# A change to a kernel

A Trainium2 kernel in raw Bass. Each change is traced through the code before it is run; then its result is given, and at the end why.

## The inputs

From the reference program:

~~~python
D_MODEL = 2048
BATCH = 1
SEQ = 512
DEPTH = 1
CHUNK = 64
N_PREV_CHUNKS = 8
BAND = N_PREV_CHUNKS + 1
REL_CLIP = 128
A_HEADS = 8
A_HEAD_DIM = 128
A_WIDTH = A_HEADS * A_HEAD_DIM
LRU_WIDTH = 512
LRU_BLOCKS = 8
LRU_BLOCK_DIM = LRU_WIDTH // LRU_BLOCKS
CONV_WIDTH = 4
LRU_C = 8.0
N_MEM = 256
C_HEADS = 4
C_HEAD_DIM = 128
C_WIDTH = C_HEADS * C_HEAD_DIM
MIX_WIDTH = A_WIDTH + LRU_WIDTH + C_WIDTH
IN_WIDTH = 3 * A_WIDTH + 2 * LRU_WIDTH + C_WIDTH
N_BRANCHES = 3
PEER_HEADS = 8
N_KEYS = 128
N_EXPERTS = N_KEYS * N_KEYS
PEER_QDIM = 256
PEER_HALF = PEER_QDIM // 2
PEER_TOPK = 16
TOK_BLOCK = 128
EPS = 1e-6
NEG = -1e30
kernel_name = "hybrid_chunk_attn_rglru_memxattn_peer"
~~~

The reference program's inputs, by name, type and shape:

~~~text
x: float32 [1, 512, 2048]
mem: float32 [1, 256, 2048]
norm1_g: float32 [2048]
w_in: float32 [2048, 4608]
attn_q_norm_g: float32 [128]
attn_k_norm_g: float32 [128]
rel_bias: float32 [8, 257]
conv_w: float32 [4, 512]
conv_b: float32 [512]
lru_wa: float32 [8, 64, 64]
lru_ba: float32 [512]
lru_wx: float32 [8, 64, 64]
lru_bx: float32 [512]
lru_lambda: float32 [512]
mem_norm_g: float32 [2048]
w_mem_kv: float32 [2048, 1024]
xq_norm_g: float32 [128]
xk_norm_g: float32 [128]
w_gate: float32 [2048, 6144]
b_gate: float32 [6144]
w_branch: float32 [2048, 2048]
w_o: float32 [2048, 2048]
norm2_g: float32 [2048]
w_peer_q: float32 [2048, 2048]
peer_keys: float32 [8, 2, 128, 128]
peer_u: float32 [16384, 2048]
peer_v: float32 [16384, 2048]
~~~

## The kernel

This version passes the check below. Parts that the changes do not touch are left out, as marked.

~~~python
from contextlib import ExitStack
import concourse.bass as bass
import numpy as np
from concourse import mybir
F32 = mybir.dt.float32
U32 = mybir.dt.uint32
F32R = mybir.dt.float32r
ALU = mybir.AluOpType
ACT = mybir.ActivationFunctionType
AX_X = mybir.AxisListType.X
P = 128
D = 2048
KC = D // P
S = 512
TT = S // P
# ... lines 16 to 18 left out
HA = 8
HC = 4
# ... lines 21 to 45 left out
SLOTS = 4
T_MK = 0
T_MV = T_MK + HC
T_LRU = T_MV + 4
# ... lines 50 to 53 left out
T_MIX = T_QC + HC + LC
# ... lines 55 to 59 left out
S_MIX = T_MIX - T_LRU
# ... lines 61 to 77 left out
A_MIX, A_WO, A_PQ = 64, 16, 16
A_ALL = A_MIX + A_WO + A_PQ
A_GATES = A_MIX - 4
A_N = 4
RINGS = 16 * (T_LRU // SLOTS)
QUIET = 10
A_SLOTS = 6
# ... lines 85 to 95 left out
NH = HA + HC
ORDER = (0, 2, 1, 3)
FILLS = 4 * (HC + LC)
def fills():
    before, behind, n = [[] for _ in range(NH)], [[] for _ in range(NH)], 2
    for h in range(NH):
# ... lines 102 to 104 left out
        for _ in range(2 if h < 6 or h == NH - 1 else 1):
# ... lines 106 to 117 left out
    def loop(self, turn, per, first=0):
# ... lines 119 to 126 left out
    def wait(self, n=None):
        n = self.start + (self.n if n is None else n)
        self.eng.wait_ge(self.sem, n if self.turn is None else self.turn * self.per + n)
def hybrid_block(nc, x_t, mem_t, g1, g2, gmem, head_g, w_memk, w_memv, w_qk, w_lru_in, w_v, rel_rev,
                 lru_w, lru_vec, w_mix, b_gate, w_o, w_pq, keys, w_exp, u_rows, v_rows, out_t):
    ctx = ExitStack()
    with ctx:
# ... lines 134 to 152 left out
        MK, MV, TZ, Z = 18448, 19472, 20496, 22544
        base = -(-nc.sbuf_base // 64) * 64
        def place(name, kib, dims, dt=F32):
            return nc.alloc_sbuf_tensor_at(name, [P, *dims], dt, offset=base + int(kib * 1024))
        xT = place("xT", 0, [KC, S])
        hT = place("hT", 32, [KC, S])
        ring = [place(f"ring{i}", 64 + 8 * i, [16, P]) for i in range(SLOTS)]
        arena = place("arena", 96, [Z + 4096])
        p_hi = place("p_hi", 80, [16, P], F32R)
        p_lo = place("p_lo", 88, [16, P], F32R)
        norm_hi = place("norm_hi", 0, [KC, S], F32R)
        norm_lo = place("norm_lo", 32, [KC, S], F32R)
        rext = place("rext", 180.0625, [EXT])[0:HA, :]
        mix_hi_b = place("mix_hi_b", 160, [KC, TM], F32R)
        mix_hi_a = place("mix_hi_a", 190.5, [KC, P], F32R)
        mix_lo = [place("mix_lo_a", 96, [HA, S], F32R), place("mix_lo_b", 152, [LC, S], F32R),
                  place("mix_lo_c", 144, [HC, S], F32R)]
        w_hi = [place(f"w_hi{i}", 80 + 16 * i, [16, P], F32R) for i in range(2)]
        w_lo = [place(f"w_lo{i}", 88 + 16 * i, [16, P], F32R) for i in range(2)]
        h_hi = place("h_hi", 32, [KC, S], F32R)
        h_lo = place("h_lo", 112, [KC, TM], F32R)
        h_tok = place("h_tok", 32, [KC, S])[:, :, TM:]
        x_tok = place("x_tok", 182, [KC, P])
        g_acc = place("g_acc", 32, [KC, S])[:, :, TM:]
        x_acc2 = place("x_acc2", 182, [KC, P])
        ohA = [place("ohA", 0, [KC, S])[:, HT * i:HT * i + HT, TM:] for i in range(2)]
        row_at = (136, 140, 190.5, 194.5)
        ohB = [place(f"ohB{i}", row_at[i], [HT, P]) for i in range(4)]
        wt = [place(f"wt{i}", (144, 164.5)[i], [NKEYS, TB]) for i in range(2)]
        act_hi = [place("act_hi", 154, [JG, ND], F32R)[:, :, :], place("act_hi2", 32, [KC, S], F32R)[:, 0:JG, 0:TM]]
        act_lo = [place("act_lo", 144, [JG, ND], F32R)[:, :, :], place("act_lo2", 32, [KC, S], F32R)[:, JG:, 0:TM]]
        act_in = [place("act_in", 144, [JG, ND])[:, :, :], place("act_in2", 32, [KC, S])[:, JG:, 0:TM]]
        wg = [place("wg", 164, [NTB, JG * TB])[:, :, :], place("wg2", 112, [NTB, JG * TB])[:, :, :]]
        whole_row = [place(f"grow{i}", (136, 190.5, 174)[i], [KC, P]) for i in range(W_BUFS)]
        grow = [whole_row[i // 2][:, 8 * (i % 2):8 * (i % 2) + 8, :].rearrange("p a n -> p (a n)") for i in range(4)]
        g_both = place("g_both", 201.75, [PAIRS, 2], U32)
        g_w = place("g_w", 202.75, [PAIRS])
        g_dot = place("g_dot", 203.25, [PAIRS])
        g_twice = place("g_twice", 203.25, [PAIRS])
        g_more = place("g_more", 203.75, [PAIRS])
        g_act = place("g_act", 203.75, [PAIRS])
        g_one = place("g_one", 201, [PAIRS], U32)
        half_rows = [w.rearrange("r (a n) -> (r a) n", a=2) for w in (u_rows, v_rows)]
        gel = [place(f"gel{i}", 198.5 + 1.25 * i, [ND]) for i in range(2)]
        rst = [place(f"rst{i}", 201 + 0.375 * i, [3, TB]) for i in range(2)]
        x_h = place("x_h", 144, [D])
        x_of = place("x_of", 180.75, [PAIRS])
        x_wof = place("x_wof", 181.25, [PAIRS])
        x_idx = place("x_idx", 190.25, [NX])
        x_w = place("x_w", 204.75, [NX])
        x_one = place("x_one", 190, [NX], U32)
        x_dot = place("x_dot", 198.5, [NX])
# ... lines 205 to 213 stand in the diff
        x2_tok = place("x2_tok", 136, [D])
        x_a = place("x_a", 190.5, [KC, P])
        h_pre = place("h_pre", 190.5, [D])
        kys_a = place("kys_a", 190.5, [2 * PH, NKEYS])
        sq_tok = place("sq_tok", 184, [S])
        q_tok = place("q_tok", 184, [S])
        q_feat = place("q_feat", 186, [4, P])
        sc_a = place("sc_a", 136, [4, 4, NKEYS])
        cand_a = place("cand_a", 188.5, [2, TOPK, TOPK])
        pick_a = place("pick_a", 190.5, [2, 2 * TOPK, TOPK])
        route_a = place("route_a", 198.5, [3, PH, TOPK])
        sv_a = place("sv_a", 200, [2, 2, TOPK])
        si_a = place("si_a", 200.25, [2, 2, TOPK], U32)
        fpos_a = place("fpos_a", 200.5, [2, TOPK], U32)
        fa_a = place("fa_a", 200.625, [2 * TOPK], U32)
        fb_a = place("fb_a", 200.75, [2 * TOPK], U32)
        fv_a = place("fv_a", 200.875, [2, TOPK])
        top_a = place("top_a", 201, [PH])
        sum_a = place("sum_a", 201.0625, [PH])
        ss_a = place("ss_a", 201.125, [4])
        root_a = place("root_a", 201.1875, [2])
        def at(offset, *dims):
            n = int(np.prod(dims))
            v = arena[:, offset:offset + n]
            if len(dims) == 1:
                return v
            names = "abcd"[:len(dims)]
            return v.rearrange(f"p ({' '.join(names)}) -> p {' '.join(names)}", **dict(zip(names[1:], dims[1:])))
        memT = at(QM, KC, MEM)
        xsq = at(KV, KC, S)
        msq = at(QC, KC, MEM)
        qT = at(QM, HA, S)
        kT = at(KV, HA, S)
        vA = at(KV + 4096, TT, HA * DH)
        qkc = at(QC, HC, S)
        gl = at(GL, LC, S)
        xl = at(XL, LC, S + TAPS - 1)
        mk = at(MK, HC, MEM)
        mv = at(MV, MT, HC * DH)
        rt = [at(Z + 1024 * i, S) for i in range(2)]
        sq = [at(Z + 1024 * i + 512, S) for i in range(2)]
        lw = at(TZ, 2, LC, P)
        xc = at(KV + 4096, LC, S)
        rg = at(KV + 6144, LC, S)
        ig = at(XL, LC, S)
        la = at(Z + 2048, LC, S)
        lr = at(TZ + 1536, S)
        fill_sq = [place(f"fill_sq{i}", 199.0625 + 2 * i, [S]) for i in range(2)]
        tb = at(TZ, HA, 2 * P)
        s_at = [P * q * (q + 1) // 2 for q in range(TT + 1)]
        s_sb = [at(Z + s_at[TT] * e, s_at[TT]) for e in range(2)]
        pT = [at(Z + 2 * s_at[TT] + (0, 512, 896, 1152)[kt], (TT - kt) * P) for kt in range(TT)]
# ... lines 266 to 278 left out
        qp = at(GL, SLOTS, S)
        sc = at(XL, SLOTS, TG, NKEYS)
# ... lines 281 to 301 left out
        x_dram = nc.dram_tensor("x_tokens", [NX, D], F32).ap()
        x2_dram = nc.dram_tensor("x2_tokens", [P, D], F32).ap()
        gel_dram = nc.dram_tensor("gelus", [NKEYS, P, ND], F32).ap()
        slot_in = [sem(f"slot_in{i}") for i in range(SLOTS)]
# ... lines 306 to 315 left out
        quarter_hi, quarter_lo = sem("quarter_hi"), sem("quarter_lo")
# ... lines 317 to 328 left out
        class Attention:
            def __init__(self, n):
                self.staged_q = sem(f"{n}_staged_q")
                self.staged_v = sem(f"{n}_staged_v")
                self.scores = sem(f"{n}_scores")
                self.taken = sem(f"{n}_taken")
# ... lines 335 to 341 left out
        heads = Attention("heads")
# ... lines 343 to 372 left out
        a_high, a_low, a_done = sem("a_high"), sem("a_low"), sem("a_done")
        a_in = slot_in + [sem(f"a_in{i}") for i in range(SLOTS, A_SLOTS)]
        a_branch = sem("a_branch")
        a_diag, a_bias = sem("a_diag"), sem("a_bias")
        a_turned, a_moved, a_wo, a_root, a_pre = sem("a_turned"), sem("a_moved"), sem("a_wo"), sem("a_root"), sem("a_pre")
        a_q_turned, a_q_feat, acc_in = sem("a_q_turned"), sem("a_q_feat"), sem("acc_in")
        dve_step, pool_step = sem("dve_step"), sem("pool_step")
        def band_s(e, q):
            return s_sb[e][:, s_at[q]:s_at[q + 1]]
        def cross_s(e, q):
            return s_sb[e][:, MEM * q:MEM * (q + 1)]
        def head_place(t, k):
            return arena[:, bass.ds((4 * t + k) * S + (t // 4) * (QC - 2 * HA * S), S)]
        def landed(eng, tile):
            eng.wait_ge(slot_in[tile % SLOTS], 16 * (tile // SLOTS + 1))
        block = ctx.enter_context(nc.Block())
        @block.sync
        def _(sync):
            def load(tile, src):
                if tile >= SLOTS:
                    sync.wait_ge(tile_done, tile - SLOTS + 1)
                slot = ring[tile % SLOTS][:, :, :].rearrange("p a b -> p (a b)")
                sync.dma_start(slot, src).then_inc(slot_in[tile % SLOTS], 16)
            def row(w, n):
                return w[bass.ds(n, 1)].rearrange("a p n -> p (a n)")
            for q in range(4):
                sync.dma_start(memT[:, 4 * q:4 * q + 4, :], mem_t[:, 4 * q:4 * q + 4, :]).then_inc(mem_in[q], 16)
            load(0, w_memk[0])
            for q in range(4):
                if q == 2:
                    load(T_MK + 1, w_memk[1])
                sync.dma_start(xT[:, 4 * q:4 * q + 4, :], x_t[:, 4 * q:4 * q + 4, :]).then_inc(x_in[q], 16)
            for k in range(2, HC):
                load(T_MK + k, w_memk[k])
            for k in range(4):
                load(T_MV + k, w_memv[k])
            sync.wait_ge(zeroed, 2)
            for side in range(2):
                for half in range(2):
                    sl = slice(64 * half, 64 * half + 64)
                    sync.dma_start(lw[sl, side, :, sl], lru_w[side, half]).then_inc(lw_in, 16)
            def load_half(slot, src):
                sync.dma_start(ring[slot][:, :, :].rearrange("p a b -> p (a b)"), src).then_inc(pair_in[slot], 16)
            for k in range(2):
                sync.wait_ge(tile_done, T_MV + k + 1)
                load_half(k, w_lru_in[k])
            def load_pairs(w, split, first, turns):
                with sync.Fori(0, turns) as t:
                    for k in range(2):
                        sync.wait_ge(quarter_lo, 8 * t + 4 * (split + k + 1))
                        load_half(k, row(w, 2 * t + first + k))
            load_pairs(w_lru_in, 0, 2, LC // 2 - 1)
            load_pairs(w_qk, S_QK - 2, 0, N_QK // 2)
            load_pairs(w_v, S_V - 2, 0, 4)
# ... lines 427 to 458 stand in the diff
                load_half(k, w_o[k])
            sync.wait_ge(tile_done, T_WO - 1)
            for q in range(4):
                sync.dma_start(xT[:, 4 * q:4 * q + 4, 0:TM], x_t[:, 4 * q:4 * q + 4, 0:TM]).then_inc(x_in[q], 16)
            load_pairs(w_o, S_WO, 2, KC // 2 - 1)
            for m_slot in range(2):
                sync.wait_ge(quarter_lo, 4 * (S_WO + KC - 1 + m_slot))
                sync.dma_start(ring[m_slot][:, :, :].rearrange("p a b -> p (a b)"), w_pq[m_slot]).then_inc(raw_in[m_slot], 16)
            def load_tile(n, src, slot, number=None):
                sync.wait_ge(split_lo, n - 1 if number is None else number)
                sync.dma_start(ring[slot][:, :, :].rearrange("p a b -> p (a b)"), src).then_inc(raw_in[slot], 16)
            def load_expert(n, slot):
                e, first_v = n - E_R, n - R_TAIL
                if n < R_V:
                    at_row = 2 * JG * (e // JG) + e % JG
                elif n < R_TAIL:
                    at_row = 2 * JG * LAG + n - R_V
                else:
                    at_row = 2 * JG * (first_v // JG) + JG + first_v % JG
                load_tile(n, w_exp[at_row], slot, parts_split(n - 2))
            def store_gelu(e, b):
                sync.wait_ge(u_gelu, e + 1)
                sync.dma_start(gel_dram[bass.ds(e, 1)].rearrange("a p n -> p (a n)"), gel[b][:, :]).then_inc(gel_out[b], 16)
            def query_loads(t, first, last):
                for k in range(6):
                    if k == 0 and not first:
                        store_gelu(2 * t - 1, 1)
                    if k == 3:
                        store_gelu(2 * t, 0)
                    n, slot = 6 * t + k + 3, (k + 3) % 2
                    if k < 2:
                        load_tile(n, row(w_pq, 4 * t + k + 2), slot)
                    elif k == 2:
                        load_tile(n, row(w_exp, 2 * t + 1), slot)
                    elif last:
                        load_expert(n, slot)
                    elif k < 5:
                        load_tile(n, row(w_pq, 4 * t + k + 1), slot)
                    else:
                        load_tile(n, row(w_exp, 2 * t + 2), slot)
            load_tile(2, w_exp[0], 0)
            query_loads(0, True, False)
            with sync.Fori(1, PH // 2 - 1) as t:
                query_loads(t, False, False)
            query_loads(PH // 2 - 1, False, True)
            def store_and_load(n, b):
                store_gelu(n - E_R - 1, (b + 1) % 2)
                load_expert(n + 3, (b + 1) % 2)
            for j in range(N_U1):
                store_and_load(R_U1 + j, j % 2)
            def store_table(block, b):
                sync.wait_ge(tab_copied, min(8 * block + 8, TAB_PARTS))
                sync.dma_start(table_dram[bass.ds(block, 1)].rearrange("a p n -> p (a n)"),
# ... lines 512 to 520 left out
            def load_weights(g, a, pieces=range(W_PIECES)):
                blocks = NTB // W_PIECES
                for p in pieces:
                    of = slice(blocks * p, blocks * (p + 1))
# ... lines 525 to 581 left out
        def _(pool):
# ... lines 583 to 590 left out
            def low_part(slot, number):
                for q in range(4):
                    part = slice(4 * q, 4 * q + 4)
                    pool.wait_ge(quarter_hi, 4 * number + q + 1)
                    nc.gpsimd.tensor_tensor(p_lo[:, part, :], ring[slot][:, part, :], p_hi[:, part, :].bitcast(F32),
                                            ALU.subtract).then_inc(quarter_lo, 1)
# ... lines 597 to 606 left out
            def v_stage(h):
                if h < HA:
                    nc.gpsimd.tensor_copy(vs[h % 2], vA[:, :, h * DH:(h + 1) * DH]).then_inc(heads.staged_v, 1)
                else:
                    j = h - HA
                    nc.gpsimd.tensor_copy(vs[h % 2][:, 0:MT, :], mv[:, :, j * DH:(j + 1) * DH]).then_inc(heads.staged_v, 1)
            def fill_low(i):
                number, q = S_QC + 1 + i // 4, i % 4
                if number == S_MIX:
                    return
                part = slice(4 * q, 4 * q + 4)
                pool.wait_ge(quarter_hi, 4 * number + q + 1)
                nc.gpsimd.tensor_tensor(p_lo[:, part, :], ring[number % 2][:, part, :], p_hi[:, part, :].bitcast(F32),
                                        ALU.subtract).then_inc(quarter_lo, 1)
# ... lines 621 to 631 left out
            pool.wait_ge(heads.scores, TT)
            q_stage(2)
            fill_low(1)
            for h in range(NH):
                for i in FILL_BEHIND[h]:
                    fill_low(i)
                if h + 3 < NH:
                    if h + 1 < HA:
                        pool.wait_ge(heads.scores, TT * (h + 2))
                    else:
                        pool.wait_ge(heads.scores, TT * HA + TT * (h + 2 - HA))
                    q_stage(h + 3)
                if h + 2 < NH:
# ... lines 645 to 649 left out
                if h + 1 < NH:
# ... lines 651 to 664 left out
            for a in range(A_ALL):
                pool.wait_ge(a_high, 2 * a + 2)
                i = 3 * (a // 16) + (a % 16 - 6) // 4 + 2
                if a < A_MIX and a % 16 in (6, 10, 14) and i < 12:
                    bias_diagonal(i)
            def low_quarters(m):
                number = S_MIX + m
                pool.wait_ge(quarter_lo, 4 * number)
                for q in range(4):
                    part = slice(4 * q, 4 * q + 4)
                    pool.wait_ge(quarter_hi, 4 * number + q + 1)
                    nc.gpsimd.tensor_tensor(p_lo[:, part, :], ring[number % 2][:, part, :], p_hi[:, part, :].bitcast(F32),
                                            ALU.subtract).then_inc(quarter_lo, 1)
# ... lines 678 to 688 left out
            def low(n, b):
                pool.wait_ge(split_hi, n + 1)
                nc.gpsimd.tensor_tensor(w_lo[b][:, :, :], ring[b][:, :, :], w_hi[b][:, :, :].bitcast(F32),
# ... lines 692 to 694 left out
            for q in range(4):
                part = slice(4 * q, 4 * q + 4)
                nc.gpsimd.tensor_tensor(w_lo[0][:, part, :], ring[1][:, part, :], w_hi[0][:, part, :].bitcast(F32), ALU.subtract
                                        ).then_inc(second_lo if q < 3 else split_lo, 1)
            pool.wait_ge(third_hi, 1)
            nc.gpsimd.tensor_tensor(w_lo[0][:, 0:4, :], ring[0][:, 0:4, :], w_hi[0][:, 0:4, :].bitcast(F32), ALU.subtract
# ... lines 701 to 710 left out
            for k in range(NS):
                part, of = slice(NX * k, NX * k + NX), slice(NX * k, NX * k + NX)
# ... lines 713 to 737 left out
        def _(act_e):
# ... lines 739 to 741 left out
            for dst, src in ((vecs[:, 0:KC], g1), (vecs[:, KC:2 * KC], g2),
                             (hgain[:, :], head_g), (bgate[:, :], b_gate), (lvec[:, :, :], lru_vec)):
                act_e.dma_start(dst, src).then_inc(vec_in, 16)
# ... lines 745 to 752 left out
            for m in range(MT):
                ins = f(root[:, m:m + 1], bank[6 + m][:, 0:1], ACT.Sqrt, scale=1.0 / D, bias=eps[:, 0:1])
# ... lines 755 to 762 left out
            for k in range(HC):
# ... lines 764 to 773 left out
                if k == 1:
                    act_e.wait_ge(norm_ss, 3)
                    f(rtx, bank[6][:, :], ACT.Sqrt, scale=1.0 / D, bias=eps[:, 0:1]).then_inc(norm_rt, 1)
# ... lines 777 to 782 left out
            def high_part(slot, number, tiles, used, quarters=range(4)):
                act_e.wait_ge(pair_in[slot], 16 * tiles)
                for q in quarters:
# ... lines 786 to 789 left out
                    part = slice(4 * q, 4 * q + 4)
                    f(p_hi[:, part, :], ring[slot][:, part, :]).then_inc(quarter_hi, 1)
            act_e.wait_ge(tile_done, T_MV + 3)
            act_e.wait_ge(pair_in[0], 16)
            for q in range(4):
                f(p_hi[:, 4 * q:4 * q + 4, :], ring[0][:, 4 * q:4 * q + 4, :]).then_inc(quarter_hi, 1)
# ... lines 796 to 840 left out
            act_e.wait_ge(rel_moved, 32)
            act_e.dma_start(tb, bass.AP(rel_dram, P - 1, [[HA * EXT - 1, P], [EXT, HA], [1, 2 * P]])).then_inc(rel_moved, 16)
            for half in range(2):
                for n in range(3):
                    two_ahead(T_V + 4 * half + n)
                act_e.wait_ge(tile_done, T_V + 4 * half + 4)
                for m in range(TT):
                    f(vA[:, m, 512 * half:512 * half + 512], bank[4 * half + m][:, :]).then_inc(v_copied, 1)
                if half == 0:
                    two_ahead(T_V + 3)
            def exps(h):
                e = h % 2
                for i in range(TT):
                    if h < HA:
                        q = ORDER[i]
                        act_e.wait_ge(heads.shifted, TT * h + i + 1)
                        f(band_s(e, q), band_s(e, q), ACT.Exp, bias=nmax[:, e, q:q + 1],
                          accum_out=ssum[:, e, q:q + 1]).then_inc(heads.exped, 1)
                    else:
                        act_e.wait_ge(heads.shifted, TT * HA + TT * (h - HA) + (i + 1 if i < 2 else TT))
                        f(cross_s(e, i), cross_ps[i], ACT.Exp, bias=nmax[:, e, i:i + 1], scale=SCALE,
                          accum_out=ssum[:, e, i:i + 1]).then_inc(heads.exped, 1)
            def copies(h):
                if h <= HA:
                    act_e.wait_ge(heads.mixed, h)
                else:
                    act_e.wait_ge(heads.mixed, HA + h - HA)
                if h < HA:
                    for kt in range(TT):
                        act_e.wait_ge(heads.turned, TT * h + (TT if kt else 1))
                        f(pT[kt], t_ps[kt]).then_inc(heads.probsT, 1)
                else:
                    for kt in range(MT):
                        act_e.wait_ge(heads.turned, TT * HA + MT * (h - HA) + (MT if kt else 1))
                        f(pTc[kt], bank[4 + kt][:, :]).then_inc(heads.probsT, 1)
            def fill_high(i):
                number, k = S_QC + 1 + i // 4, i // 4
                if number < S_MIX:
                    high_part(number % 2, number, number // 2 + 1, T_LRU + number, (i % 4,))
                elif i % 4 == 3:
                    act_e.wait_ge(tile_done, T_MIX)
                if i % 4 == 3:
                    if 2 <= k < HC + 2:
                        act_e.wait_ge(qc_ok, k - 1)
                    elif k >= HC + 2:
                        act_e.wait_ge(gl_ok, k - HC - 1)
                    if k < HC:
                        f(qkc[:, k, :], fill_ps[k % 2]).then_inc(acc_copied, 1)
                        f(fill_sq[k % 2][:, :], fill_ps[k % 2], ACT.Square).then_inc(qc_sq, 1)
                    else:
                        f(fill_sq[k % 2][:, :], fill_ps[k % 2], ACT.Gelu_apprx_tanh).then_inc(gl_gelu, 1)
                if i % 4 == 2 and 1 <= k <= HC:
                    act_e.wait_ge(qc_ss, k)
# ... lines 894 to 907 stand in the diff
            for h in range(2):
                exps(h)
                fill_high(h)
            for h in range(NH):
                copies(h)
                if h == NH - 1:
                    a_high_part(0)
                for i in FILL_BEFORE[h]:
                    fill_high(i)
                if h + 2 < NH:
                    exps(h + 2)
                for i in FILL_BEHIND[h]:
                    fill_high(i)
            def four(b):
                return bank[b][:, :].rearrange("p (t j) -> p t j", t=4)
            def a_sigmoid(i):
                act_e.wait_ge(a_bias, i + 1)
                if i >= 3:
                    act_e.wait_ge(merged_ok, i // 3)
                f(sig_a[:, i % 3, :], bank[i % 3][:, :], ACT.Sigmoid).then_inc(gate_ok, 1)
            def a_merged_high(g):
                act_e.wait_ge(a_turned, g + 1)
                f(norm_hi[:, 4 * g:4 * g + 4, TM:], four((6, 7, 0, 5)[g])).then_inc(m_hi_ok, 1)
            def a_second(i):
                act_e.wait_ge(a_wo, i + 1)
                f(x2_tok[:, S * i:S * i + S], bank[1 + i][:, :]).then_inc(x2_ok, 1)
                f(sq_tok[:, :], bank[1 + i][:, :], ACT.Square, accum_out=ss_a[:, i:i + 1]).then_inc(x2_ok, 1)
            def a_queries(j):
                act_e.wait_ge(a_done, A_MIX + A_WO + 4 * j + 4)
                if j:
                    act_e.wait_ge(a_q_turned, j)
                f(q_tok[:, :], bank[1 + j % 2][:, :]).then_inc(pq_copied, 1)
            def a_queries_turned(j):
                act_e.wait_ge(a_q_turned, j + 1)
                if j:
                    act_e.wait_ge(pq_scores, j)
                f(q_feat[:, :, :], four(3)).then_inc(a_q_feat, 1)
            def a_score_copy(j):
                act_e.wait_ge(pq_scores, j + 1)
                if j == 0:
                    act_e.wait_ge(a_moved, 48)
                    act_e.wait_ge(a_pre, 2)
                f(sc_a[:, j, :, :], four(4)).then_inc(sc_copied, 1)
            def a_token_copy(g):
                act_e.wait_ge(tok_mm, g + 1)
                f(h_tok[:, 4 * g:4 * g + 4, :], four(6 + g % 2)).then_inc(tok_copied, 1)
            for a in range(A_ALL):
                if a:
                    a_high_part(a)
                if a < A_MIX + 2 and a >= 5 and (a - 2) % 4 == 3 and (a - 2) // 4 % 4 < 3:
                    a_sigmoid(3 * ((a - 2) // 16) + (a - 2) // 4 % 4)
                if a == A_GATES + 2:
                    for g in range(3):
                        a_merged_high(g)
                if a == A_MIX + 2:
                    a_merged_high(3)
                if a >= A_MIX + 5 and a <= A_MIX + 17 and (a - A_MIX - 5) % 4 == 0:
                    a_second((a - A_MIX - 5) // 4)
                if a == A_MIX + 17:
# ... lines 967 to 969 left out
                    f(root_a[:, 0:1], root_a[:, 1:2], ACT.Sqrt, scale=1.0 / D, bias=eps[:, 0:1]).then_inc(a_root, 1)
# ... lines 971 to 980 left out
            act_e.wait_ge(a_done, A_ALL)
            high_part(S_MIX % 2, S_MIX, S_MIX // 2 + 1, T_LRU + S_MIX)
# ... lines 983 to 988 left out
            act_e.wait_ge(a_low, 2 * A_ALL)
            branch_copies(0)
            def next_tile(c, b, quarters=range(4)):
                high_part((b + 1) % 2, 4 * c + S_MIX + b + 1, 2 * c + (S_MIX + b + 1) // 2 + 1, 4 * c + T_MIX + b + 1,
# ... lines 993 to 1033 left out
            f(w_hi[1][:, :, :], ring[0][:, :, :]).then_inc(split_hi, 1)
            act_e.wait_ge(raw_in[1], 16)
            act_e.wait_ge(tile_done, T_PQ)
            f(w_hi[0][:, :, :], ring[1][:, :, :]).then_inc(split_hi, 1)
            def third_high(q):
# ... lines 1039 to 1042 left out
                part = slice(4 * q, 4 * q + 4)
                f(w_hi[0][:, part, :], ring[0][:, part, :]).then_inc(third_hi if q < 3 else split_hi, 1)
            act_e.wait_ge(norm_ss, 4)
            f(root[:, 0:TG], bank[6][:, 0:TG], ACT.Sqrt, scale=1.0 / D, bias=eps[:, 0:1]).then_inc(norm_rt, 1)
# ... lines 1047 to 1055 left out
            def high_ahead(n, b):
                act_e.wait_ge(raw_in[b], n * 8 + (32 - 8 * b))
                f(w_hi[b][:, :, :], ring[b][:, :, :]).then_inc(split_hi, 1)
# ... lines 1059 to 1114 left out
            def table_block(t, b, first, parts=8):
# ... lines 1116 to 1120 left out
                elif b:
# ... lines 1122 to 1135 left out
            def high_half(n, b, half):
                part = slice(half * (KC // 2), (half + 1) * (KC // 2))
                f(w_hi[b][:, part, :], ring[b][:, part, :]).then_inc(split_hi, 1)
# ... lines 1139 to 1185 left out
        def _(dve):
# ... lines 1187 to 1294 left out
                        lru_factors(k)
                    if t == 2:
                        lru_scan(k)
            dve.wait_ge(rel_moved, 48)
            v.memset(tb[0:CHUNK, :, 2 * P - CHUNK:], NEG).then_inc(bias_ok, 1)
            dve.wait_ge(bias_ok, 1)
            def shift(e, q, row, scale, done):
                step(v.reduce_max(smax[:, e, q:q + 1], row, AX_X))
                v.tensor_scalar(nmax[:, e, q:q + 1], smax[:, e, q:q + 1], scale, None, ALU.mult).then_inc(done, 1)
            def take(h):
                e = h % 2
                if h >= HA:
                    for q in range(TT):
                        dve.wait_ge(heads.scores, TT * HA + TT * (h - HA) + (q + 1 if q < 2 else TT))
                        shift(e, q, cross_ps[q], -SCALE, heads.shifted)
                    return
                if h >= 2:
                    dve.wait_ge(heads.turned, TT * (h - 1))
                for i, q in enumerate(ORDER):
                    dve.wait_ge(heads.scores, TT * h + max(i + 1, 2))
                    near = max(q - 1, 0) * P
                    w = (q + 1) * P
                    row = band_s(e, q)
                    if near:
                        st.did(v.tensor_scalar(row[:, 0:near], band_ps[q][:, 0:near], SCALE, tb[:, h, 0:1], ALU.mult, ALU.add))
                    v.scalar_tensor_tensor(out=row[:, near:w], in0=band_ps[q][:, near:w], scalar=SCALE,
                                           in1=tb[:, h, 2 * P - (w - near):], op0=ALU.mult, op1=ALU.add
                                           ).then_inc(heads.taken, 1)
                    if near:
                        st.wait()
                    dve.wait_ge(heads.taken, TT * h + i + 1)
                    shift(e, q, row, -1.0, heads.shifted)
            def scale(h):
                e = h % 2
                for i in range(TT):
                    q = ORDER[i] if h < HA else i
                    s_q = band_s(e, q) if h < HA else cross_s(e, q)
                    dve.wait_ge(heads.exped, TT * h + i + 1)
                    step(v.reciprocal(rinv[:, e, q:q + 1], ssum[:, e, q:q + 1]))
                    v.tensor_scalar(s_q, s_q, rinv[:, e, q:q + 1], None, ALU.mult).then_inc(heads.probs, 1)
            def put(h):
                j = h if h < HA else h - HA
                dve.wait_ge(heads.mixed, h + 1)
                v.tensor_scalar((qT if h < HA else qkc)[:, j, :], bank[4][:, :], 1.0, None, ALU.mult).then_inc(heads.out, 1)
            def fill_end(i):
                k = i // 4
                if i % 4 == 2 and 1 <= k <= HC:
                    r = fill_sq[(k - 1) % 2][:, :]
                    dve.wait_ge(qc_rt, k)
                    step(v.reciprocal(r, r))
                    v.scalar_tensor_tensor(out=qkc[:, k - 1, :], in0=qkc[:, k - 1, :], scalar=hgain[:, 2:3], in1=r,
                                           op0=ALU.mult, op1=ALU.mult).then_inc(qc_ok, 1)
                if i % 4 == 3 and k >= HC:
# ... lines 1348 to 1354 stand in the diff
                    dve.wait_ge(a_high, 2 * a + half + 1)
                    v.tensor_tensor(lo[:, part], raw[:, part], hi[:, part].bitcast(F32), ALU.subtract).then_inc(a_low, 1)
            take(0)
            scale(0)
            take(1)
            for h in range(NH):
                if h + 2 < NH:
                    take(h + 2)
                if h + 1 < NH:
                    scale(h + 1)
                else:
                    a_low_part(0)
                put(h)
                for i in FILL_BEFORE[h] + FILL_BEHIND[h]:
                    fill_end(i)
            dve.wait_ge(gl_ok, LC)
            dve.wait_ge(heads.out, HA + HC)
            def a_split(a):
                for k in (2 * a, 2 * a + 1):
                    v.tensor_copy(mix_hi_a[:, k, :], branches[k][:, TM:]).then_inc(branch_high, 1)
                for k in (2 * a, 2 * a + 1):
                    dve.wait_ge(branch_high, k + 1)
                    v.tensor_tensor(branch_lo[k][:, TM:], branches[k][:, TM:], mix_hi_a[:, k, :].bitcast(F32), ALU.subtract
                                    ).then_inc(a_branch, 1)
            def a_weigh(nb, b):
                dve.wait_ge(a_done, 16 * nb + (16 if b else 15))
                dve.wait_ge(gate_ok, 3 * nb + b + 1)
                v.tensor_tensor(sig_a[:, b, :], sig_a[:, b, :], bank[3 + b][:, :], ALU.mult).then_inc(y_used, 1)
            def a_merge(nb):
                dve.wait_ge(y_used, 3 * nb + 3)
                step(v.tensor_tensor(sig_a[:, 0, :], sig_a[:, 0, :], sig_a[:, 1, :], ALU.add))
                v.tensor_tensor(m_tok[:, S * nb:S * nb + S], sig_a[:, 0, :], sig_a[:, 2, :], ALU.add).then_inc(merged_ok, 1)
            def a_merged_low(g):
                part = slice(4 * g, 4 * g + 4)
                dve.wait_ge(m_hi_ok, g + 1)
                v.tensor_tensor(norm_lo[:, part, TM:], bank[(6, 7, 0, 5)[g]][:, :].rearrange("p (t j) -> p t j", t=4),
                                norm_hi[:, part, TM:].bitcast(F32), ALU.subtract).then_inc(m_ready, 1)
            def a_norm():
                dve.wait_ge(x2_ok, 8)
                v.reduce_sum(root_a[:, 1:2], ss_a[:, :], AX_X).then_inc(a_root, 1)
                dve.wait_ge(a_root, 2)
                step(v.reciprocal(root_a[:, 0:1], root_a[:, 0:1]))
                for half in range(2):
                    part = slice(D // 2 * half, D // 2 * (half + 1))
                    v.tensor_scalar(h_pre[:, part], x2_tok[:, part], root_a[:, 0:1], None, ALU.mult).then_inc(a_pre, 1)
                for c in range(KC):
                    dve.wait_ge(h2_hi, 4 * (c // 4) + 4)
                    v.scalar_tensor_tensor(out=norm_lo[:, c, TM:], in0=bank[(5, 6, 7, 0)[c // 4]][:, (c % 4) * P:(c % 4 + 1) * P],
                                           scalar=vecs[:, KC + c:KC + c + 1], in1=norm_hi[:, c, TM:].bitcast(F32),
                                           op0=ALU.mult, op1=ALU.subtract).then_inc(h2_ready, 1)
            for a in range(A_ALL):
                if a:
                    a_low_part(a)
# ... lines 1408 to 1414 left out
                if a >= 16 and a % 16 == 0 and a <= A_MIX:
                    a_weigh(a // 16 - 1, 0)
                if a >= 16 and a % 16 == 1 and a <= A_MIX + 1:
# ... lines 1418 to 1420 left out
                if a == A_MIX + 2:
                    a_merged_low(3)
                if a == A_MIX + A_WO + 1:
                    a_norm()
            def best16(groups):
# ... lines 1426 to 1429 left out
                for half in (slice(0, 8), slice(8, 16)):
# ... lines 1431 to 1487 left out
            halves = [slice(half * (KC // 2), (half + 1) * (KC // 2)) for half in range(2)]
# ... lines 1489 to 1529 left out
            def low_quarter(m, q):
                number, part = S_MIX + m, slice(4 * q, 4 * q + 4)
                dve.wait_ge(quarter_hi, 4 * number + q + 1)
                v.tensor_tensor(p_lo[:, part, :], ring[number % 2][:, part, :], p_hi[:, part, :].bitcast(F32), ALU.subtract
                                ).then_inc(quarter_lo, 1)
# ... lines 1535 to 1566 left out
            dve.wait_ge(quarter_lo, 4 * (S_MIX + QUIET))
# ... lines 1568 to 1586 left out
            v.tensor_tensor(w_lo[1][:, :, :], ring[0][:, :, :], w_hi[1][:, :, :].bitcast(F32), ALU.subtract).then_inc(split_lo, 1)
# ... lines 1588 to 1604 left out
            for q in range(1, 4):
                part = slice(4 * q, 4 * q + 4)
# ... lines 1607 to 1611 left out
                v.tensor_tensor(w_lo[0][:, part, :], ring[0][:, part, :], w_hi[0][:, part, :].bitcast(F32), ALU.subtract
# ... lines 1613 to 1655 left out
            def low(b, number):
                dve.wait_ge(split_hi, number)
                v.tensor_tensor(w_lo[b][:, :, :], ring[b][:, :, :], w_hi[b][:, :, :].bitcast(F32), ALU.subtract
# ... lines 1659 to 1691 left out
            def low_half(b, n, half):
                part = slice(half * (KC // 2), (half + 1) * (KC // 2))
                dve.wait_ge(split_hi, parts_split(n, half))
                v.tensor_tensor(w_lo[b][:, part, :], ring[b][:, part, :], w_hi[b][:, part, :].bitcast(F32), ALU.subtract
# ... lines 1696 to 1703 left out
            def add_outputs(n, q):
                dve.wait_ge(tile_done, n + T_PQ + 1)
                two = slice(2 * q, 2 * q + 2)
# ... lines 1707 to 1814 left out
        def _(pe):
            def mm(out, lhsT, rhs, start=True, stop=True):
                return nc.tensor.matmul(out, lhsT, rhs, start=start, stop=stop)
            def project(n, out, rhs):
                landed(pe, n)
                for k in range(KC):
                    ins = mm(out, ring[n % SLOTS][:, k, :], rhs(k), start=(k == 0), stop=(k == KC - 1))
# ... lines 1822 to 1846 left out
            for c in range(KC):
                pe.wait_ge(mem_h, c + 1)
                ins = mm(bank[0][:, 0:MEM], ring[0][:, c, :], memT[:, c, :], start=(c == 0), stop=(c == KC - 1))
# ... lines 1850 to 1867 left out
            for n in range(4):
                landed(pe, T_MV + n)
                w = ring[n][:, :, :].rearrange("p (c a) b -> p c (a b)", c=4)
# ... lines 1871 to 1879 left out
            def project_split(number, out, r_hi, r_lo, between=None):
                for q in range(4):
                    pe.wait_ge(quarter_lo, 4 * number + q + 1)
# ... lines 1883 to 1920 left out
            for half in range(2):
                if half:
                    pe.wait_ge(head_rt, HC + N_QK)
                for n in range(4):
                    wh, wl = (w[:, :, :].rearrange("p (c a) b -> p c (a b)", c=4) for w in (p_hi, p_lo))
                    for c in range(4):
                        pe.wait_ge(quarter_lo, 4 * (S_V + 4 * half + n) + c + 1)
                        for m in range(TT):
                            if half == 0 and n == 0 and c == 0:
                                pe.wait_ge(head_sq, HC + N_QK - TT + m + 1)
                            tok = slice(m * P, (m + 1) * P)
# ... lines 1932 to 1936 left out
            def head_scores(h):
                if h < HA:
                    pe.wait_ge(heads.staged_q, h + 1)
                    pe.wait_ge(heads.taken, TT * h)
                    for q in ORDER:
                        mm(band_ps[q], qs[h % 2][:, q * P:(q + 1) * P], kT[:, h, 0:(q + 1) * P]).then_inc(heads.scores, 1)
                else:
                    j = h - HA
                    pe.wait_ge(heads.staged_q, HA + j + 1)
                    pe.wait_ge(heads.taken, TT * HA)
                    pe.wait_ge(heads.exped, TT * HA + TT * j)
                    for q in range(TT):
                        mm(cross_ps[q], qs[h % 2][:, q * P:(q + 1) * P], mk[:, j, :]).then_inc(heads.scores, 1)
# ... lines 1950 to 1973 left out
            def mix_head(h):
                e = h % 2
                if h < HA:
                    pe.wait_ge(heads.staged_v, h + 1)
# ... lines 1978 to 1981 left out
                else:
                    j = h - HA
                    pe.wait_ge(heads.staged_v, HA + j + 1)
# ... lines 1985 to 1988 left out
            def fill(i):
# ... lines 1990 to 1992 left out
                elif q == 0 and k >= HC + 2:
                    pe.wait_ge(gl_gelu, k - HC - 1)
                pe.wait_ge(quarter_lo, 4 * (S_QC + k) + q + 1)
# ... lines 1996 to 2008 left out
            for h in range(NH):
# ... lines 2010 to 2012 left out
                if h + 2 < NH:
# ... lines 2014 to 2017 left out
            def a_part(a, to, of_hi, of_lo, closes=True):
                for c in range(8):
                    if c % 4 == 0:
                        pe.wait_ge(a_low, 2 * a + c // 4 + 1)
                    k = 8 * (a % 2) + c
                    out, first, last = to(k)
                    ins = split_mm(out[:, 2 * P * (a // 2 % 2):2 * P * (a // 2 % 2 + 1)], of_hi(k), of_lo(k),
                                   a_hi[a % 2][:, c, :], a_lo[a % 2][:, c, :], k == first, closes and k == last)
# ... lines 2026 to 2053 left out
            def a_turn(src, g, to):
                for t in range(4):
                    ins = nc.tensor.transpose(bank[to][:, P * t:P * t + P], src[:, S * g + P * t:S * g + P * t + P], ident[:, :])
# ... lines 2057 to 2090 left out
            for i in range(4):
                pe.wait_ge(*((gate_ok, 11), (gate_ok, 12), (y_used, 10), (y_used, 11))[i])
                for n in range(4):
# ... lines 2094 to 2097 left out
                    a_part(A_MIX + 4 * i + n, whole(1 + i), a_norm_hi, a_norm_lo, closes=False)
# ... lines 2099 to 2106 left out
            for j in range(4):
                if j >= 2:
                    pe.wait_ge(pq_copied, j - 1)
                for kq in range(4):
                    if j == 0:
                        pe.wait_ge(h2_ready, KC if kq else 8)
                    a_part(A_MIX + A_WO + 4 * j + kq, whole(1 + j % 2), a_norm_hi, a_norm_lo)
# ... lines 2114 to 2119 left out
            def b_gate(c, b, between=None):
                project_split(4 * c + S_MIX + b, bank[b][:, 0:TM], norm_hi[:, :, 0:TM], norm_lo[:, :, 0:TM], between)
            def b_branches(c):
                first = (0, HA, HA + LC, KC)
                for n in range(KC):
                    if n % 4 == 0:
                        pe.wait_ge(quarter_lo, 16 * c + 4 * (S_MIX + 3) + n // 4 + 1)
# ... lines 2127 to 2150 left out
            for q in range(4):
                pe.wait_ge(quarter_lo, 4 * S_WO + q + 1)
# ... lines 2153 to 2171 left out
            def scores(n, k):
# ... lines 2173 to 2177 left out
            def query(t, k, n, b, first, pair=False):
                pe.wait_ge(split_lo, n + 1)
                for c in range(KC):
                    ins = split_mm(bank[k % 2][:, 0:TM], w_hi[b][:, c, :], w_lo[b][:, c, :], h_hi[:, c, 0:TM], h_lo[:, c, :],
                                   c == 0, c == KC - 1)
                    if c == KC // 2 - 1 and k % 2:
                        if not pair:
                            pe.wait_ge(sc_copied, 4 * t + k + A_N - 4)
                        scores(4 * t + k - 1, k - 1)
# ... lines 2187 to 2201 left out
            def last_scores(t, k, first):
                if not first:
                    pe.wait_ge(sc_copied, 4 * t + k + A_N - 3)
                scores(4 * t + k, k)
# ... lines 2206 to 2229 left out
            for part in range(4):
                if part == 0:
                    pe.wait_ge(second_lo, 4)
                elif part < 3:
# ... lines 2234 to 2237 left out
                if part in (1, 2):
                    scores(part - 1, part - 1)
# ... lines 2240 to 2297 left out
            def v_products(g, a, n0):
                for c in range(KC):
# ... lines 2300 to 2309 left out
                    elif c > 1:
# ... lines 2311 to 2343 left out
def layout(a):
# ... lines 2345 to 2350 left out
    mix = np.stack([*(stationary(a["w_gate"][:, b * D:(b + 1) * D]) for b in range(3)), stationary(a["w_branch"])], axis=1)
# ... lines 2352 to 2354 left out
    return {
# ... lines 2356 to 2364 left out
        "w_o": stationary(a["w_o"]), "w_pq": stationary(a["w_peer_q"]),
# ... lines 2366 to 2369 left out
def kernel(**inputs):
# ... lines 2371 to 2379 left out
    return np.ascontiguousarray(o.transpose(2, 1, 0).reshape(1, S, D))
~~~

## The check

Each version is built for the chip and then run in the instruction-level simulator with its race detector on. The run must end, and the outputs must be finite and agree with the reference within bounds. A version can fail by a data race, a semaphore race, a deadlock, NaN or inf, wrong values, a read of memory that it has not written, or a refusal by the build. The simulator fills memory that was never written with NaN and refuses most reads of bytes that still belong to an earlier tile.

## Change 1, to the kernel above

~~~diff
--- before.py
+++ after.py
@@ -205,9 +205,9 @@
         x_act = place("x_act", 198.75, [NX])
         x_sel = place("x_sel", 204.5, [NX])
         ident_r = place("ident_r", 204.75, [P], F32R)
-        a_raw = [ring[0][:, :, :], ring[1][:, :, :]] + [place(f"a_raw{kib}", kib, [16, P])[:, :, :] for kib in (128, 176, 160, 168)]
+        a_raw = [place(f"a_raw{kib}", kib, [2, KC, P])[:, :, :, :] for kib in (120, 64, 160)]
         a_hi = [place("a_hi", 112, [8, 2 * P], F32R), place("a_hi_p", 80, [8, 2 * P], F32R)]
-        a_lo = [place("a_lo", 120, [8, 2 * P], F32R), place("a_lo_p", 88, [8, 2 * P], F32R)]
+        a_lo = [place("a_lo", 176, [8, 2 * P], F32R), place("a_lo_p", 88, [8, 2 * P], F32R)]
         sig_a = place("sig_a", 184, [3, S])
         bias_d = [place(f"bias_d{i}", 198.5 + 2 * i, [4, P]) for i in range(2)]
         m_tok = place("m_tok", 136, [D])
@@ -427,32 +427,30 @@
             load_pairs(w_qk, S_QC - 2, N_QK, HC // 2)
             load_pairs(w_lru_in, S_QC + HC - 2, LC, LC // 2)
             mix_of = w_mix.rearrange("(c f) p n -> c f p n", f=4)
-            def quarter_of(a):
-                i, first, part = a // 4, a // 2 % 2 * 2, slice(D // 2 * (a % 2), D // 2 * (a % 2 + 1))
+            def tile_of(a):
+                i, n = a // 4, a % 4
                 if a < A_MIX:
-                    at_tile = 4 * (i // 4) + first
-                    src = mix_of[at_tile:at_tile + 2, i % 4, :, part]
-                else:
-                    w, i = (w_o, i - A_MIX // 4) if a < A_MIX + A_WO else (w_pq, i - (A_MIX + A_WO) // 4)
-                    src = w[4 * i + first:4 * i + first + 2, :, part]
-                return src.rearrange("t p n -> p t n")
+                    return mix_of[4 * (i // 4) + n, i % 4, :, :]
+                if a < A_MIX + A_WO:
+                    return w_o[a - A_MIX]
+                return w_pq[a - A_MIX - A_WO]
             for a in range(A_ALL):
-                if a < 2:
-                    sync.wait_ge(quarter_lo, 4 * (S_MIX - 1 + a))
-                elif a == 2:
+                if a == 0:
+                    sync.wait_ge(heads.scores, TT * HA)
+                elif a == 1:
                     sync.wait_ge(heads.staged_v, HA)
-                elif a == 3:
-                    sync.wait_ge(heads.taken, TT * HA)
+                elif a < 4:
+                    sync.wait_ge(quarter_lo, 4 * (S_MIX - 3 + a))
                 elif a < A_SLOTS:
                     sync.wait_ge(heads.mixed, NH)
                 else:
-                    sync.wait_ge(a_low, 2 * (a - A_SLOTS + 1))
-                sync.dma_start(a_raw[a % A_SLOTS].rearrange("p (t c) j -> p t (c j)", t=2), quarter_of(a)
+                    sync.wait_ge(a_low, 4 * (a // 2 - 2))
+                sync.dma_start(a_raw[a // 2 % 3][:, a % 2].rearrange("p c j -> p (c j)"), tile_of(a)
                                ).then_inc(a_in[a % A_SLOTS], 16)
                 if a == A_MIX + 3:
                     sync.wait_ge(a_done, A_MIX)
                     sync.dma_start(x_a[:, :, :], x_t[:, :, TM:]).then_inc(a_moved, 16)
-            sync.wait_ge(a_low, 2 * (A_ALL - 1))
+            sync.wait_ge(a_low, 2 * (A_ALL - 2))
             load_pairs(w_mix, S_MIX - 2, 0, 2 * KC)
             for k in range(2):
                 sync.wait_ge(quarter_lo, 4 * (S_WO - 1 + k))
@@ -894,14 +892,16 @@
                     f(fill_sq[(k - 1) % 2][:, :], fill_ps[(k - 1) % 2], ACT.Sqrt, scale=1.0 / DH,
                       bias=eps[:, 0:1]).then_inc(qc_rt, 1)
             def a_high_part(a):
-                act_e.wait_ge(a_in[a % A_SLOTS], (RINGS if a % A_SLOTS < SLOTS else 0) + 16 * (a // A_SLOTS + 1))
+                if a % 2 == 0:
+                    for i in (a, a + 1):
+                        act_e.wait_ge(a_in[i % A_SLOTS], (RINGS if i % A_SLOTS < SLOTS else 0) + 16 * (i // A_SLOTS + 1))
                 if a == 0:
                     act_e.wait_ge(heads.scores, TT * HA)
                 elif a == 1:
                     act_e.wait_ge(tile_done, T_MIX)
                 else:
                     act_e.wait_ge(a_done, a - 1)
-                src = a_raw[a % A_SLOTS].rearrange("p (t c) j -> p c t j", t=2)
+                src = a_raw[a // 2 % 3].rearrange("p t c j -> p c t j")[:, 8 * (a % 2):8 * (a % 2) + 8]
                 for half in range(2):
                     part = slice(4 * half, 4 * half + 4)
                     f(a_hi[a % 2][:, part, :].rearrange("p c (t j) -> p c t j", t=2), src[:, part]).then_inc(a_high, 1)
@@ -1348,7 +1348,10 @@
                     dve.wait_ge(gl_gelu, k - HC + 1)
                     v.tensor_tensor(gl[:, k - HC, :], gl[:, k - HC, :], fill_sq[k % 2][:, :], ALU.mult).then_inc(gl_ok, 1)
             def a_low_part(a):
-                raw = a_raw[a % A_SLOTS].rearrange("p (t c) j -> p c t j", t=2)
+                raw = a_raw[a // 2 % 3].rearrange("p t c j -> p c t j")[:, 8 * (a % 2):8 * (a % 2) + 8]
+                if a == 0:
+                    dve.wait_ge(heads.taken, TT * HA)
+                    dve.wait_ge(heads.staged_v, NH)
                 hi, lo = (w[a % 2][:, :, :].rearrange("p c (t j) -> p c t j", t=2) for w in (a_hi, a_lo))
                 for half in range(2):
                     part = slice(4 * half, 4 * half + 4)
~~~

### Trace

1. Hunks in order.
 - Places: `a_raw` goes from six 8 KiB tiles (ring0, ring1, 128, 176, 160, 168) to three 16 KiB pairs at 120, 64 and 160 KiB. `a_lo[0]` moves from 120 to 176.
 - Sync queue: `tile_of` loads a whole tile of 2048 columns instead of half of two tiles. The start waits for a = 0..5, the reuse wait and the final `a_low` wait change.
 - ACT: `a_high_part` waits for both DMAs at even a, and slices the pair by `8 * (a % 2)`.
 - DVE: `a_low_part` slices the same way, and at a = 0 adds waits on `heads.taken` and `heads.staged_v`.

2. Sizes. [2, 16, 128] fp32 is 16,384 bytes, so the pairs cover 120-136, 64-80 and 160-176. `a_lo[0]` is 8*256*4 = 8,192 bytes, 176-184. `a_hi[0]` is 112-120, and `a_hi_p`/`a_lo_p` are 80-96. `sig_a` starts at 184 and `m_tok` at 136. None of these overlap, and the space total does not grow.

3. Does the data arrive in the old arrangement? Old a = 0 held tiles 0,1 with K chunks 0-7, and a = 1 the same tiles with chunks 8-15. New a = 0 loads all of tile 0 into half 0 and a = 1 all of tile 1 into half 1. The view `p t c j -> p c t j` with `[:, 0:8]` for a = 0 and `[:, 8:16]` for a = 1 gives the old contents. Middle: a = 50 has i = 12, n = 2, so `mix_of[4*3+2, 0]`; the old first was 2, tiles 14 and 15. At a = 64, `w_o[0]`; at a = 79, `w_o[15]`; at a = 80, `w_pq[0]`; at a = 95, `w_pq[15]`. Old w_o at a = 79 was 4*3+2, +2 tiles = 14 and 15, half 1: same pair. Values close.

4. Operand shapes. The DMA destination `a_raw[..][:, a % 2]` is [128, 16, 128] flattened to 2048, against a source [128, 2048]. The ACT and DVE views are partition plus c(4), t(2), j(128), the same number of dimensions as before, with the t step now 2048 instead of 1024. The step is within one partition, so the Trainium skill's SBUF rule that later dimensions stay in the partition is kept. Alignment is 4 bytes. Legal.

5. Arena addresses. From `qT = at(QM, HA, S)` (4096 floats) and the 96 KiB start, with QM taken as 0 and KV as 4096 (the constants are left out), `kT` is 112-128 KiB and `vA` 128-144. The fixed names agree: MV = 19472 is 172.06 KiB, TZ = 20496 is 176.06 KiB, Z = 22544 is 184.06 KiB.

6. Is a = 0 into 120-128 too early? It waits `heads.scores >= 32`. PE adds 4 per self-attention head and head 7's last matmul brings it to 32; matmuls complete in program order. Those are the last reads of kT heads 4-7, which are the bytes at 120-128. Later counts come from cross heads reading `mk`. The load now lands before the last heads finish, unlike the old late `a_lo` write; lines 266 to 278 could place a buffer there, but besides `kT` no printed name in use during the heads does. The printed readers are closed by that wait.

7. a = 1 into 128-136 waits `heads.staged_v >= HA`. Pool's `nc.gpsimd.tensor_copy(vs[h % 2], vA[:, :, h * DH:(h + 1) * DH])` is the reader, and 8 means all eight heads are copied. The eight Q7 cores join before an instruction signals, as the Trainium skill states of completion. The old a = 2 had this wait for this tile. `xc` at KV+4096 is from the LRU stage, before vA is filled. Closed.

8. a = 2 and 3 go to ring0 and ring1. The wait is `4 * (S_MIX - 3 + a)`: 4*(S_MIX-1) and 4*S_MIX, exactly the old a = 0 and 1 values for the same bytes. S_MIX = 4 + 16 + 8 + 8 = 36 if the tile names count as they read, so tile 34 is slot 0 and 35 slot 1. Closed. a = 4 and 5 use 160-176 with `heads.mixed >= NH`, bytes and wait as before.

9. `a_lo[0]` at 176-184. At 176.00-176.06 lie the last 16 floats of `mv` (19472 + 1024 = 20496 against 20480). Their reader is `v_stage(11)`. Could DVE overwrite them first? `dve.wait_ge(heads.staged_v, NH)` requires 12, so that copy has finished. The rest is `tb`, read by DVE in `take`; `dve.wait_ge(heads.taken, TT * HA)` covers the reads by `scalar_tensor_tensor`, and `st.wait()` the `near` ones. Both closed.

10. Can those new DVE waits hang? DVE reaches a = 0 in h = 11, after `take(11)` and `scale(11)`. Pool's `v_stage(11)` belongs to its h = 9 trip, under `if h + 2 < NH`; lines 645 to 649 are left out, but the buffer it reuses is head 9's, whose `mix_head` needs from DVE only what it has already produced. No cycle shows.

11. Does ACT hang at `a_high_part(0)`, ahead of its last fills? It needs DMAs 0 and 1, which wait on scores 32 and staged_v 8, neither dependent on those fills. Sync must first pass `load_pairs(w_lru_in, ...)`, whose last wait is 4*(S_MIX-2); the old loop passed it before a stricter wait of 4*(S_MIX-1). DMAs 2 and 3 need all fills, and ACT first waits for them at `a_high_part(2)`, after the head loop. Closed.

12. Reuse. a = 6 and 7 wait `a_low >= 4`, so both parts 0 and 1 (two increments each) are done with pair 0. a = 50 waits 4*(25-2) = 92, parts 0-45, and its old pair is 44,45. a = 95 waits 180, parts 0-89; its old pair is 88,89. ACT's reads are ordered before DVE's through `a_high`. Closed.

13. Semaphores. The DMA for a increments `a_in[a % 6]` by 16; ACT expects 16*(a//6+1), plus RINGS = 32 on four slots. The next use of one semaphore is a+6, issued only after part a is low-split, which follows its wait. For odd a, part a-1 has waited for both. No two DMAs on one semaphore overlap.

14. Lookahead. `a_high_part(66)` needs 66 and 67, both issued before the stop at a = 67 on `a_done >= 64`. Parts 0-63 need nothing later. After it, 68 and 69 wait `a_low >= 128`, parts 0-63. No deadlock.

15. Leaving the phase. Pair 46 (a = 92,93) is 46 % 3 = 1, the ring; `a_low >= 2*94` = 188 covers parts 0-93. Pair 47 is at 160. `mix_hi_b` covers 160-184, now over `a_lo[0]`, which PE reads through part 94. The printed ACT order is `a_done >= A_ALL`, then `a_low >= 2 * A_ALL`, then `branch_copies(0)`. If that is its first writer, as the name and `a_low` wait suggest, both PE and DVE readers have finished. `h_lo` at 112-136 belongs to later phases.

16. Weighing. No fault found in the printed lines. The riskiest access is DVE's first `a_lo[0]` write over the tail of `mv` and over `tb`, closed by `dve.wait_ge(heads.staged_v, NH)` with the `heads.taken` wait; second is the early DMA over kT, closed by `heads.scores >= TT * HA`. The remaining doubt is buffers in the left-out lines. Forecast: it passes.

Verdict before the run: it passes the check (chance of passing: 86 in 100).

### Result

The version passed the check. It also gave the right result on a Trainium2 chip.

## Why change 1 passed

A near version failed with a data race:

~~~text
RaceCondition: Single-core race (core 0)
WRITE(a_lo_121) without proper synchronization with prior op READ(arena_55) which is Pool instruction #177, but this WRITE is only synchronized with Pool instructions through #175.
Prior Instruction I-1448 :  PL TensorCopy wait:S[heads_mixed]>=10 out=[dt.float32@arena_55_set+17920:[[26640, 128], [1, 256]]] in=[dt.float32@arena_55_set+19856:[[26640, 128], [512, 2], [1, 128]]]  update:S[heads_staged_v]++1
[cut]
~~~

From that version to this one:

~~~diff
--- before.py
+++ after.py
@@ -1352,4 +1352,5 @@
                 if a == 0:
                     dve.wait_ge(heads.taken, TT * HA)
+                    dve.wait_ge(heads.staged_v, NH)
                 hi, lo = (w[a % 2][:, :, :].rearrange("p c (t j) -> p c t j", t=2) for w in (a_hi, a_lo))
                 for half in range(2):
~~~

The easiest place to break was the move of `a_lo[0]` to 176 KiB. `mv` starts at float 19472 and holds 1024 floats, so it ends at 20496. From the arena's start at 96 KiB, 176 KiB is float 20480, so the first 16 floats of `a_lo[0]` are the tail of `mv`.

The last reader of that tail is Pool's `v_stage(11)`. The near version lacks `dve.wait_ge(heads.staged_v, NH)`. Its message names `WRITE(a_lo_121)` against a Pool TensorCopy reading from 19856 with [512, 2] and [1, 128]. 19856 is 19472 + 3 * 128, head j = 3, so h = 11, and the second block, 20368 to 20495, includes 20480 to 20495.

Without the line, DVE's printed order comes from `put(10)`, whose `dve.wait_ge(heads.mixed, h + 1)` means 11, and from its own `a_high` wait, behind ACT's `copies(11)`, which waits `heads.mixed` of 11 and `heads.turned` of head 11. Both imply `mix_head(10)` and so staged_v of 11, but not the twelfth copy. `a_low_part(0)` stands before `put(11)`. This fits "only synchronized with Pool instructions through #175" against #177.

With NH = 12 the write waits for that copy. `heads.taken >= TT * HA`, with `st.wait()` for the `near` reads, covers `tb` in the rest of the buffer. The rule is the message's: one engine's write needs a synchronised order after another engine's earlier read of the same bytes.

The trace in hindsight. Step 9 decided it: it found the 16 shared floats, the reader `v_stage(11)` and the wait for 12.

Step 1 is false in saying that the start waits for a = 0..5 change: those for a = 4 and 5 stay `heads.mixed >= NH`, as step 8 says.

Step 11 is false in "DMAs 2 and 3 need all fills". DMA 2 waits `4 * (S_MIX - 1)`, so fill tile S_MIX - 1 is not needed; only DMA 3, at `4 * S_MIX`, needs the low parts of all fill tiles. The conclusion of no hang stands.

Step 10 placed `v_stage(11)` behind head 9 from left-out lines; the message's `heads_mixed` >= 10 agrees with that. Steps 6 and 15 left buffers in unprinted lines open, and step 15 guessed that `branch_copies(0)` is the first writer. The pass shows no fault there in the simulator, and the chip run gave the right result.

To carry over. When a buffer moves to new bytes, compute its overlap with each older view down to the last floats, and check that the new writer's waits cover the last reader's final count, directly or implied by another semaphore, and not only an earlier one.
